# A change to a kernel

A Trainium2 kernel in raw Bass. Each change is traced through the code before it is run; then its result is given, and at the end why.

## The inputs

From the reference program:

~~~python
D_MODEL = 1024
BATCH = 1
SEQ = 512
DEPTH = 1
SB_HEADS = 8
SB_HEAD_DIM = 64
SB_WIDTH = SB_HEADS * SB_HEAD_DIM
MLA_HEADS = 8
MLA_NOPE_DIM = 64
MLA_ROPE_DIM = 32
MLA_V_DIM = 64
MLA_Q_RANK = 384
MLA_KV_RANK = 256
MLA_WIDTH = MLA_HEADS * MLA_V_DIM
MLA_QK_DIM = MLA_NOPE_DIM + MLA_ROPE_DIM
Q_BLOCK = 128
ROPE_BASE = 10000.0
EPS = 1e-6
SPLITS = (SB_WIDTH, SB_WIDTH, SB_WIDTH, SB_WIDTH,
          MLA_Q_RANK, MLA_KV_RANK, MLA_ROPE_DIM, MLA_WIDTH,
          D_MODEL, D_MODEL)
IN_WIDTH = int(sum(SPLITS))
SPLIT_POINTS = tuple(int(v) for v in np.cumsum(SPLITS)[:-1])
PLE_DIM = 256
MIX_WIDTH = D_MODEL
GDN_WIDTH = D_MODEL // 2
GDN_HEAD_DIM = 128
GDN_HEADS = GDN_WIDTH // GDN_HEAD_DIM
FOX_WIDTH = MIX_WIDTH - GDN_WIDTH
FOX_HEAD_DIM = 64
FOX_HEADS = FOX_WIDTH // FOX_HEAD_DIM
CONV_WIDTH = 4
CHUNK = 64
D_FF = -(-8 * D_MODEL // (3 * 256)) * 256
IN_SIZES = [3 * GDN_WIDTH, GDN_WIDTH, GDN_HEADS, GDN_HEADS, 3 * FOX_WIDTH, FOX_HEADS]
def setup_inputs(seed=0):
    out = dict(first_inputs(seed))
    for name, value in second_inputs(seed + 1).items():
        if name != "x":
            out[name + "_2"] = value
    return out
def setup_inputs(seed=0):
    import zlib
    import numpy as np
    out = dict(_drawn_inputs(seed))
    spreads = {}
    factors = {'b_ada': 7.882,
     'norm_gain': 8.0,
     'q_norm_gain': 8.0,
     'w_uq': 5.191,
     'kv_norm_gain': 8.0,
     'ple_norm_w_2': 3.625}
    for name, (base, spread) in spreads.items():
        noise = np.random.default_rng([zlib.crc32(name.encode()), seed]).standard_normal(out[name].shape)
        drawn = base * np.exp(spread * noise) if base else spread * noise
        out[name] = __import__('jax').numpy.asarray(drawn.astype(out[name].dtype))
    for name, factor in factors.items():
        out[name] = (out[name] * factor).astype(out[name].dtype)
    return out
~~~

## The kernel

This version passes the check below. Parts that the changes do not touch are left out, as marked.

~~~python
import math
from contextlib import ExitStack
import concourse.bass as bass
import numpy as np
from concourse import mybir
F32 = mybir.dt.float32
F32R = mybir.dt.float32r
I32 = mybir.dt.int32
BF16 = mybir.dt.bfloat16
ALU = mybir.AluOpType
ACT = mybir.ActivationFunctionType
AX = mybir.AxisListType
S = 512
D = 1024
NB = D // 128
EPS = 1e-6
NEG = -float(2 ** 100)
FFB = 22
EXPLN = "natural_log_exp_and_others"
SILU = "silu_and_others"
O_IDENT, O_NIDENT, O_ONES, O_NONES, O_TRI, O_COL = 0, 128, 256, 384, 512, 640
NCST = 648
R_MC, R_MS, R_MG = (128 * i for i in range(3))
NRC = 384
G_LM, G_LT = 0, 640
NGC = 768
V_NG, V_BA, V_AN, V_FN, V_PN, V_LN = 0, 8, 32, 40, 48, 56
V_QN, V_KN, V_GN, V_CV = 64, 67, 69, 70
V_DT, V_FB, V_AL, V_N1 = 118, 119, 120, 121
NVEC = 129
def chunks():
# ... lines 32 to 48 left out
    for j in range(FFB):
        out += [("gt", j, 8, 128), ("up", j, 8, 128)]
    for m in range(NB):
        out += [("dn", 3 * m, 8, 128), ("dn", 3 * m + 1, 8, 128), ("dn", 3 * m + 2, 6, 128)]
    out += [("pg", i, 8, 128) for i in range(8)]
    return out
def build(nc, w_all, cst_d, rc_d, gc_d, rm_d, vec_d, x_d, c_d, pos_d, ada_d, p_d, out_d, dump=None):
    PLAN = chunks()
# ... lines 57 to 61 left out
    with top:
        def sem(n):
            return top.enter_context(nc.semaphore(n))
        queue = {e: [] for e in "SGATV"}
        done = {e: sem("s_" + n) for e, n in zip("GATV", ("pool", "act", "pe", "dve"))}
        count = {e: 0 for e in "GATV"}
        def op(e, fn, *waits, inc=True):
            queue[e].append((waits, fn, inc))
            if inc:
                count[e] += 1
                return (done[e], count[e])
            return None
        def V(fn, *w): return op("V", fn, *w)
        def A(fn, *w): return op("A", fn, *w)
        def G(fn, *w): return op("G", fn, *w)
        def T(fn, *w, inc=False): return op("T", fn, *w, inc=inc)
        dsem = {}
        def DMA(name, dst, src, *w):
            if name not in dsem:
                dsem[name] = [sem("d_" + name), 0]
            d = dsem[name]
            d[1] += 16
            s = d[0]
            queue["S"].append((w, lambda e: e.dma_start(dst, src).then_inc(s, 16), False))
            return (s, d[1])
# ... lines 87 to 108 left out
        def GDMA(name, dst, src, *w):
            s = sem("d_" + name)
            queue["G"].append((w, lambda e: e.dma_start(dst, src).then_inc(s, 16), False))
            return (s, 16)
        def sb(stack, name, shape, dt=F32):
            return stack.enter_context(nc.sbuf_tensor(name, shape, dt))
        PB = [top.enter_context(nc.psum_tensor(f"pb{i}", [128, 512], F32)) for i in range(8)]
        free = [[] for _ in range(8)]
        cst = sb(top, "cst", [128, NCST])
        vec = sb(top, "vec", [128, NVEC])
        xT = sb(top, "xT", [128, NB, S])
        NRAW, NHL, LOOK = 3, 4, 2
        raw = sb(top, "raw", [128, NRAW, 1024])
# ... lines 122 to 127 left out
        rsb = sb(top, "rsb", [128, S])
        tmpf = sb(top, "tmpf", [128, 2, S])
        mod = sb(top, "mod", [128, 24])
        sc8 = sb(top, "sc8", [128, 16])
        epsc = sb(top, "epsc", [128, 5])
        t_cst = DMA("cst", cst[:, :], cst_d)
# ... lines 134 to 136 left out
        def cb(o):
            return cst[:, o:o + 128]
        def fr(ap):
            return ap.bitcast(F32)
        def vc(i, p0=0, p1=128):
            return vec[p0:p1, i:i + 1]
# ... lines 143 to 152 left out
        class Stream:
            def __init__(self):
                self.dma, self.cv, self.next = 0, 0, 0
                self.tok, self.conv = {}, {}
                self.rawfree = [[] for _ in range(NRAW)]
                self.hlfree = [[] for _ in range(NHL)]
                self.hl = 0
            def load(self, i):
                if i != self.dma or i >= len(PLAN):
                    return
                self.dma += 1
                _, _, kb, n = PLAN[i]
                r = i % NRAW
                src = w_all[OFF[i]:OFF[i] + 128 * kb * n].rearrange("(p n) -> p n", p=128)
                self.tok[i] = DMA(f"raw{r}", raw[:, r, 0:kb * n], src, *self.rawfree[r])
            def convert(self, upto):
                while self.cv < min(upto, len(PLAN)):
# ... lines 170 to 180 left out
                    src = raw[:, r, 0:w]
                    hi, lo = whi[:, h, 0:w], wlo[:, h, 0:w]
                    th = A(lambda e, a=hi, b=src: e.activation(a, b, ACT.Copy), self.tok[i], *self.hlfree[h])
                    tl = V(lambda e, a=lo, b=src, c=fr(hi): e.tensor_tensor(a, b, c, ALU.subtract),
                           th, *self.hlfree[h])
                    self.rawfree[r] = [th, tl]
                    self.load(i + NRAW)
                    self.conv[i] = (h, tl, hi.rearrange("p (k n) -> p k n", k=kb),
                                    lo.rearrange("p (k n) -> p k n", k=kb))
            def get(self, name, idx, look=LOOK):
                while PLAN[self.next][0] == "ada":
                    self.next += 1
                i = self.next
                assert PLAN[i][:2] == (name, idx), (PLAN[i], name, idx)
                self.next += 1
                self.convert(i + 1 + look)
                h, tl, hi, lo = self.conv.pop(i)
                return hi, lo, tl, h
        st = Stream()
        gate_tok = []
        def ada_gate(w, i, tw):
            t = V(lambda e: e.tensor_tensor_reduce(out=gjunk[0][:, :], in0=w, in1=gcb[0][:, :], scale=1.0, scalar=0.0,
                                                   op0=ALU.mult, op1=ALU.add, accum_out=mod[:, i:i + 1]),
                  tw, *gcb[1], *gate_tok[-1:])
            gate_tok.append(t)
            return t
        gjunk, gcb = [None], [None, []]
        def mm3(out, lh, ll, rh, rl, start, stop, *w):
            T(lambda e: e.matmul(out, lh, rl, start=start, stop=False, skip_group_check=True), *w)
            T(lambda e: e.matmul(out, ll, rh, start=False, stop=False, skip_group_check=True))
            return T(lambda e: e.matmul(out, lh, rh, start=False, stop=stop, skip_group_check=True), inc=True)
        def project(name, idx, m, bank, act, n0=0, kbs=None, start=True, stop=True, chunk=None, order=None, ktok=None):
            hi, lo, tw, slot = chunk or st.get(name, idx)
            ah, al, at_ = act
            kbs = list(kbs or range(hi.shape[1]))
            qs_ = list(order or range(len(kbs)))
            for q in qs_:
                k, first = kbs[q], q == qs_[0]
                w = [at_[k]]
                if first:
                    w += [tw] + (free[bank] if start else [])
                t = mm3(PB[bank][0:m, :], hi[:, q, n0:n0 + m], lo[:, q, n0:n0 + m], ah[:, k, :], al[:, k, :],
                        start and first, stop and q == qs_[-1], *w)
                if ktok is not None:
# ... lines 225 to 227 left out
        def group(items):
            return [(st.get(name, idx, look=0), m, bank) for name, idx, m, bank in items]
        def project_group(chs, act, order=range(8)):
# ... lines 231 to 233 left out
            for k in order:
                for (hi, lo, tw, slot), m, bank in chs:
                    w = [at_[k]] + ([tw] + free[bank] if k == order[0] else [])
                    t = mm3(PB[bank][0:m, :], hi[:, k, 0:m], lo[:, k, 0:m], ah[:, k, :], al[:, k, :],
                            k == order[0], k == order[-1], *w)
                    if k == order[-1]:
# ... lines 240 to 243 left out
        def project_nat(name, count_, kper, banks, act):
            ah, al, at_ = act
            last = count_ * kper - 1
            for c in range(count_):
                hi, lo, tw, slot = st.get(name, c)
                for q in range(kper):
                    k = c * kper + q
                    for t in range(4):
                        cs = slice(128 * t, 128 * t + 128)
                        w = [at_[k], tw] + (free[banks[t]] if k == 0 else [])
                        tok = mm3(PB[banks[t]][:, :], ah[:, k, cs], al[:, k, cs], hi[:, q, :], lo[:, q, :],
                                  k == 0, k == last, *w)
                st.hlfree[slot] = [tok]
            return tok
        def split(f, hi, lo, tf, *w):
            th = A(lambda e: e.activation(hi, f, ACT.Copy), tf, *w)
            return V(lambda e: e.tensor_tensor(lo, f, fr(hi), ALU.subtract), th, tf, *w)
        sqfree = [[], []]
        sqn = [0]
        def square_in(src, first, tsrc, *w):
            i = sqn[0] % 2
            sqn[0] += 1
            dst = ssq[:, :] if first else sq[:, i, :]
            ts = A(lambda e: e.activation(dst, src, ACT.Square), tsrc, *w, *([] if first else sqfree[i]))
            if not first:
                prev = square_in.tok
                ts = V(lambda e: e.tensor_tensor(ssq[:, :], ssq[:, :], dst, ALU.add), ts, prev)
                sqfree[i] = [ts]
            square_in.tok = ts
            return ts
        ssq_read = [[]]
        def rsqrt_rows(bank, n, eps_n, dst, tsrc, bias=0.0, src=None, *w, more=None):
            src = ssq[:, :] if src is None else src
            tm = T(lambda e: e.matmul(PB[bank][:, :], ones, src, start=True, stop=more is None), tsrc, *free[bank], inc=True)
            if more:
                tm = T(lambda e: e.matmul(PB[bank][:, :], ones, more[0], start=False, stop=True), more[1], inc=True)
            tl = A(lambda e: e.activation(dst, PB[bank][:, :], ACT.Ln, bias=eps_n, scale=1.0 / n), tm, *w)
            free[bank] = [tl]
            te = A(lambda e: e.activation(dst, dst, ACT.Exp, scale=-0.5, bias=bias), tl)
            return te, tm
        def last_square(src, tsrc):
            i = sqn[0] % 2
            sqn[0] += 1
            return (sq[:, i, :], A(lambda e: e.activation(sq[:, i, :], src, ACT.Square), tsrc, *sqfree[i])), i
        def fence():
            return [(done[e], count[e]) for e in "GATV" if count[e]]
        def norm_split(gcol, te, tok_x, hhi, hlo, hfree, rs=None, then=None):
            rs = rsb[:, :] if rs is None else rs
            toks, reads = [], []
            fb = [[], []]
            for b in range(NB):
                t = tmpf[:, b % 2, :]
                tf = V(lambda e, t=t, b=b: e.scalar_tensor_tensor(t, xT[:, b, :], gcol(b), rs, ALU.mult, ALU.mult),
                       te, tok_x[b], *fb[b % 2], *hfree)
                reads.append(tf)
                tl = split(t, hhi[:, b, :], hlo[:, b, :], tf, *hfree)
                fb[b % 2] = [tl]
                toks.append(tl)
                if b == 0 and then:
                    then()
# ... lines 304 to 310 left out
        def preload(name, *w):
            queue["A"].append((w, lambda e: e.preload_act_table_set(name), False))
        ple = nc.dram_tensor("ple_scratch", (D, S), F32, kind="Internal").ap()
        one = ExitStack()
        with one:
            zs = sb(one, "zs", [128, 8, S])
            cosk, sink = (sb(one, n, [128, S]) for n in ("cosk", "sink"))
            krs = sb(one, "krs", [96, S])
            gbt = sb(one, "gbt", [128, NB, S])
            hhi = sb(one, "hhi", [128, NB, S], F32R)
            hlo = sb(one, "hlo", [128, NB, S], F32R)
            gst = ExitStack()
            cbt = sb(gst, "cbt", [128, D])
# ... lines 324 to 328 left out
            adab = sb(pre, "adab", [128, 8, D])
# ... lines 330 to 334 left out
            t_pos = GDMA("pos", posi[:, :], pos_d.to_broadcast([128, S]))
            t_x = [DMA(f"x{b}", xT[:, b, :], x_d[b * 128:b * 128 + 128, :]) for b in range(NB)]
            t_p = DMA("p", pf[:, :, :], p_d.rearrange("(a p) n -> p a n", p=128))
            for i in range(NRAW):
                st.load(i)
            def ada_rows(n):
                return ada_d[128 * (n // 2) + 1024 * (n % 2):128 * (n // 2) + 1024 * (n % 2) + 128, :]
            t_ada = [DMA(f"ada{n}", adab[:, n, :], ada_rows(n)) for n in range(8)]
            t = G(lambda e: e.tensor_copy(ang[:, :], posi[:, :]), t_pos)
            t = G(lambda e: e.tensor_scalar(ang[:, :], ang[:, :], cst[:, O_COL:O_COL + 1], None, ALU.mult), t, t_cst)
            parts, rest = [], 2 * math.pi
            for _ in range(4):
                q = 2.0 ** (math.floor(math.log2(rest)) - 11)
                parts.append(math.floor(rest / q) * q)
                rest -= parts[-1]
            for step_ in (2048.0, 1.0):
                t = G(lambda e, s_=step_: e.tensor_scalar(rn[:, :], ang[:, :], 1 / (2 * math.pi * s_), 12582912.0,
                                                          ALU.mult, ALU.add), t)
                t = G(lambda e: e.tensor_scalar(rn[:, :], rn[:, :], 12582912.0, None, ALU.subtract), t)
                for pt in parts:
                    t = G(lambda e, k=-step_ * pt: e.tensor_scalar(rk[:, :], rn[:, :], k, None, ALU.mult), t)
                    t = G(lambda e: e.tensor_tensor(ang[:, :], ang[:, :], rk[:, :], ALU.add), t)
            lim = float(np.float32(3.1415925))
            t_ang = G(lambda e: e.tensor_scalar(ang[:, :], ang[:, :], lim, -lim, ALU.min, ALU.max), t)
            preload(EXPLN)
            for b in range(NB):
                i = b % 2
                ts = A(lambda e, b=b, i=i: e.activation(sq[:, i, :], xT[:, b, :], ACT.Square), t_x[b], *sqfree[i])
                tm = T(lambda e, b=b, i=i: e.matmul(PB[7][:, :], ones, sq[:, i, :], start=b == 0, stop=b == 7),
                       ts, t_cst, inc=True)
                sqfree[i] = [tm]
            tl = A(lambda e: e.activation(rsb[:, :], PB[7][:, :], ACT.Ln, bias=eps_c, scale=1.0 / D), tm, t_eps)
            te = A(lambda e: e.activation(rsb[:, :], rsb[:, :], ACT.Exp, scale=-0.5), tl)
            free[7] = [tl]
            t_xr = [V(lambda e, b=b: e.tensor_tensor(xT[:, b, :], xT[:, b, :], rsb[:, :], ALU.mult), te, t_x[b])
                    for b in range(NB)]
            tpl = [split(pf[:, k, :], phi[:, k, :], plo[:, k, :], t_p) for k in range(2)]
            gjunk[0], gcb[0], gcb[1] = junk, cbt, [t_c]
            t_ple = []
            for i in range(2):
                ch = st.get("pp", i, 2 - i)
                for q in range(4):
                    m = 4 * i + q
                    b = m % 4
                    tp = project(None, None, 128, b, (phi, plo, tpl), n0=128 * q, chunk=ch)
                    te = A(lambda e, m=m, b=b: e.activation(zs[:, m, :], PB[b][:, :], ACT.Copy, scale=0.5), tp, t_rc)
                    free[b] = [te]
                    t_ple.append(DMA("ple", ple[128 * m:128 * m + 128, :], zs[:, m, :], te))
            t_ple = t_ple[-1]
            t_bc = V(lambda e: e.tensor_scalar(sc8[:, 0:8], vec[:, V_BA + 8:V_BA + 16], 1.0, None, ALU.add), t_vec)
            th, fb, t_xused = [], [[], []], []
            chs = group([("sbq", 0, 128, 0)])
            for b in range(NB):
                if b == 3:
                    chs += group([("sbq", i, 128, i) for i in range(1, 4)])
                for n in (2 * b, 2 * b + 1):
                    t = V(lambda e, n=n: e.tensor_tensor_reduce(
                        out=junk[:, :], in0=adab[:, n % 8, :], in1=cbt[:, :], scale=1.0, scalar=0.0, op0=ALU.mult,
                        op1=ALU.add, accum_out=mod[:, n // 2 + 8 * (n % 2):n // 2 + 8 * (n % 2) + 1]),
                        t_ada[n], t_c, *gate_tok[-1:])
                    gate_tok.append(t)
                    if n < 8:
                        t_ada.append(DMA(f"ada{8 + n}", adab[:, n, :], ada_rows(8 + n), t))
                t1 = V(lambda e, b=b: e.tensor_tensor(mod[:, b:b + 1], mod[:, b:b + 1], vc(V_BA + b), ALU.add), t, t_vec)
                t2 = V(lambda e, b=b: e.scalar_tensor_tensor(sc8[:, b:b + 1], mod[:, 8 + b:9 + b], sc8[:, b:b + 1],
                                                             vc(V_NG + b), ALU.add, ALU.mult), t, t_bc)
                y = tmpf[:, b % 2, :]
                tf = V(lambda e, y=y, b=b: e.tensor_scalar(y, xT[:, b, :], sc8[:, b:b + 1], mod[:, b:b + 1],
                                                           ALU.mult, ALU.add), t1, t2, t_xr[b], *fb[b % 2])
                t_xused.append(tf)
                tl = split(y, hhi[:, b, :], hlo[:, b, :], tf)
                fb[b % 2] = [tl]
                th.append(tl)
            h1 = (hhi, hlo, th)
            if dump: dump("h1", [(hhi, "r")], DMA, fence, emit)
            def drain(g):
                for _ in g:
                    pass
            def step(g, n=1):
                for _ in range(n):
                    next(g, None)
            ring = [0]
            def nextbank(n=4):
                b = ring[0] % n
                ring[0] += 1
                return b
            preload(SILU)
            ts = A(lambda e: e.activation(sink[:, :], ang[:, :], ACT.Sin), t_ang, t_rc)
            tc = A(lambda e: e.activation(rn[:, :], ang[:, :], ACT.Abs), t_ang)
            t_cos = A(lambda e: e.activation(cosk[:, :], rn[:, :], ACT.Sin, scale=-1.0, bias=hpi_c), tc, t_eps)
            preload(EXPLN)
            t_rope = V(lambda e: e.tensor_scalar(sink[:, :], sink[:, :], cst[:, O_COL + 1:O_COL + 2], None, ALU.mult), ts)
            f_pre = fence()
            pre.close()
            gax = xT
            LEN = [512, 384, 256, 128]
            BK = [0, 1, 2, 1]
            BO = [0, 0, 0, 384]
            SO = [0, 512, 1024, 896]
            THIRDS = ((0, 512), (1, 512), (2, 256))
            qs = 96 ** -0.5
            SWAP = [(i + 16) % 32 for i in range(32)]
            rope_free, rope_pool = [[*fb[0], *fb[1]], [t_xr[-1]]], []
            ropes, square_reads = [0], {}
            tga, tgb, tzs, tcq = [None] * 8, [None] * 8, [None] * 8, [None] * 5
            late = {}
            def rope(bank, dst, tp, *w):
                i = ropes[0] % 2
                ropes[0] += 1
                buf = (tmpf, sq)[i]
                if i:
                    w0 = (*sqfree[0], *sqfree[1])
                else:
                    w0 = ()
                x, r0, r1 = PB[bank][64:96, :], buf[64:96, 0, :], buf[64:96, 1, :]
                t1 = V(lambda e: e.stream_shuffle(r0, x, SWAP), tp, *rope_free[i], *w0)
                t2 = V(lambda e: e.tensor_tensor(r1, x, cosk[64:96, :], ALU.mult), tp, t_cos, *rope_free[i], *w0)
                t1 = V(lambda e: e.tensor_tensor(r0, r0, sink[64:96, :], ALU.mult), t1, t_rope)
                t3 = G(lambda e: e.tensor_tensor(dst, r0, r1, ALU.add), t1, t2, *rope_pool, *w)
                rope_free[i] = [t3]
                rope_pool[:] = [t3]
                if i:
                    sqfree[0], sqfree[1] = [t3], [t3]
                return t2, t3
            def latent_norm(lo_, n_, g_, rk):
                te, tm = rsqrt_rows(6, rk, eps_c, rsb[:, :], square_in.tok, 0.0, None, *t_xr, *(late["rsb"] if lo_ else []))
                ssq_read[0] = [tm]
                for m in range(n_):
                    k = lo_ + m
                    tcq[k] = V(lambda e, k=k, g=g_ + m: e.scalar_tensor_tensor(
                        gbt[:, k, :], gbt[:, k, :], vc(g), rsb[:, :], ALU.mult, ALU.mult), te, square_reads[k])
                late["rsb"] = [tcq[lo_ + n_ - 1]]
            def filler_a():
# ... lines 468 to 477 left out
                tp = project("kr", 0, 96, 7, h1)
                t2, late["kr"] = rope(7, krs[64:96, :], tp)
                free[7] = [t2]
                yield
                latent_norm(3, 2, V_KN, 256)
# ... lines 483 to 487 left out
                for m in range(6):
                    b = 0 if m == 4 else 7
                    tp = project("ga", m, 128, b, h1)
                    tga[m] = V(lambda e, m=m, b=b: e.tensor_copy(gax[:, m, :], PB[b][:, :]), tp, t_xused[m])
                    free[b] = [tga[m]]
                    yield
                tps = [project("ga", m, 128, b, h1) for m, b in ((6, 0), (7, 3))]
                yield
                for m, b in ((6, 0), (7, 3)):
                    tga[m] = A(lambda e, m=m, b=b: e.activation(gax[:, m, :], PB[b][:, :], ACT.Copy), tps[m - 6], t_xused[m])
                    free[b] = [tga[m]]
            fa = filler_a()
            t_oa = [None] * 4
            with ExitStack() as s1:
# ... lines 502 to 514 left out
                def evac_q(m, b, tp):
                    for r in range(2):
                        te = A(lambda e, b=b, m=m, r=r: e.activation(
                            qp[64 * r:64 * r + 64, 2 * m + r, :], PB[b][64 * r:64 * r + 64, :], ACT.Copy, scale=0.125),
                            tp, *f_pre)
                        tqp.append(te)
                    free[b] = [te]
# ... lines 522 to 530 left out
                for t_ in range(4):
                    te = A(lambda e, t_=t_: e.activation(sbv[:, t_, :], PB[3 + t_][:, :], ACT.Copy), tp, *f_pre)
                    free[3 + t_] = [te]
                t_sbv = te
# ... lines 535 to 537 left out
                def sb_qk(h):
                    z = 3 * (h % 2)
                    for kb in (0, 1, 3, 2):
                        n, o = LEN[kb], BO[kb]
                        out = PB[z + BK[kb]][:, o:o + n]
                        T(lambda e, out=out, kb=kb, first=kb != 3: e.matmul(
                            out, kp[:, h // 2, 128 * kb:128 * kb + 128], qp[:, h, 128 * kb:512],
                            start=first, stop=False, skip_group_check=True), tqp[h], tz[h % 2], tkp[h // 2], *free[z + BK[kb]])
                        tqk[h] = T(lambda e, out=out: e.matmul(out[:, 0:128], identB, msB, start=False, stop=False,
                                                               skip_group_check=True), t_rc, inc=True)
                def sb_pre(h):
                    z, i = 3 * (h % 2), h % 2
                    for b, n in THIRDS:
                        t1 = V(lambda e, b=b, n=n: e.tensor_scalar(sp[:, i, 512 * b:512 * b + n], PB[z + b][:, 0:n], 40.0,
                                                                   None, ALU.min), tqk[h], *use[i])
                    t1 = A(lambda e: e.activation(sp[:, i, :], sp[:, i, :], ACT.Exp), t1)
                    t1 = A(lambda e: e.activation(sp[:, i, :], sp[:, i, :], ACT.Ln, bias=one_c), t1)
                    tln[h] = t1
                def sb_pre2(h):
                    z, i, t1 = 3 * (h % 2), h % 2, tln[h]
                    for b, n in THIRDS:
                        v = sp[:, i, 512 * b:512 * b + n]
                        t2 = V(lambda e, b=b, n=n, v=v: e.tensor_tensor(v, PB[z + b][:, 0:n], v, ALU.max), t1)
                    tmx[h] = t2
                    t3 = A(lambda e: e.activation(sph[:, :], sp[:, i, :], ACT.Copy), t2, *useh[0])
                    t4 = V(lambda e: e.tensor_tensor(spl[:, 1024:], sp[:, i, 1024:], fr(sph[:, 1024:]), ALU.subtract), t3,
                           *useh[0])
                    t3 = G(lambda e: e.tensor_tensor(spl[:, 0:896], sp[:, i, 0:896], fr(sph[:, 0:896]), ALU.subtract),
                           t3, tz[1], *rope_pool, *useh[0])
                    tsp[h] = (t3, t4)
# ... lines 568 to 590 left out
                def sb_pv(pr, tw):
                    for kb in range(4):
                        for i in range(2):
                            tk = T(lambda e, kb=kb, i=i: e.matmul(
                                PB[6][64 * i:64 * i + 64, 128 * kb:512],
                                sbv[:, kb, 128 * pr + 64 * i:128 * pr + 64 * i + 64],
                                sp[:, i, SO[kb]:SO[kb] + LEN[kb]], start=kb == 0, stop=kb == 3, skip_group_check=True),
                                *tw, t_sbv, *free[6], inc=kb == 3)
                    use[0], use[1] = [tk], [tk]
                    te = V(lambda e: e.tensor_copy(qp[:, 2 * pr, :], PB[6][:, :]), tk, tqk[2 * pr], tqk[2 * pr + 1])
                    free[6] = [te]
                    t_oa[pr] = te
# ... lines 603 to 642 left out
            step(fa)
            tcl = [split(gbt[:, k, :], chi[:, k, :], clo[:, k, :], tcq[k], *f1) for k in range(5)]
            cact = (chi, clo, tcl)
            drain(fa)
# ... lines 647 to 649 left out
            for h in range(8):
# ... lines 651 to 653 left out
                tp = project(None, None, 96, b, cact, n0=96 * (h % 3), chunk=ch)
                te = A(lambda e, h=h, b=b: e.activation(qc[0:64, h, :], PB[b][0:64, :], ACT.Copy), tp, *f1)
                t2, t3 = rope(b, qc[64:96, h, :], tp, *f1)
                free[b] = [te, t2]
                tqc.append((te, t3))
            ch = st.get("uk", 0)
            for p_ in range(4):
                b = nextbank()
                tp = project(None, None, 128, b, (chi[:, 3:5, :], clo[:, 3:5, :], tcl[3:5]), n0=128 * p_, chunk=ch)
                t1 = A(lambda e, p_=p_, b=b: e.activation(kc[0:64, 2 * p_, :], PB[b][0:64, :], ACT.Copy, scale=qs), tp, *f1)
                t2 = V(lambda e, p_=p_, b=b: e.tensor_scalar(kc[0:64, 2 * p_ + 1, :], PB[b][64:128, :], qs, None, ALU.mult),
                       tp, *f1)
                free[b] = [t1, t2]
                tkc.append((t1, t2))
            hi, lo, tw, slot = st.get("uv", 0)
            for t_ in range(4):
                cs = slice(128 * t_, 128 * t_ + 128)
                b = 3 + t_
                for k in range(2):
                    tok = mm3(PB[b][:, :], chi[:, 3 + k, cs], clo[:, 3 + k, cs], hi[:, k, :], lo[:, k, :],
                              k == 0, k == 1, tw, tcl[3 + k], *free[b])
                t_vb = A(lambda e, t_=t_, b=b: e.activation(vb[:, t_, :], PB[b][:, :], ACT.Copy), tok, *f1)
                free[b] = [t_vb]
            st.hlfree[slot] = [tok]
# ... lines 678 to 680 left out
            def filler_b():
                for m in range(8):
# ... lines 683 to 687 left out
                    if m == 2:
                        preload(SILU)
                        for k in range(8):
                            tga[k] = A(lambda e, k=k: e.activation(gax[:, k, :], gax[:, k, :], ACT.Tanh, scale=0.5), tga[k])
                        preload(EXPLN)
                    if m == 7:
                        late["gb"] = tp
                        t_oh.extend(split(zs[:, k, :], hhi[:, k, :], hlo[:, k, :], tzs[k], kt[k]) for k in range(4))
                    yield
                for i in range(4):
                    ch = st.get("wa", i)
                    for q in range(2):
                        m = 2 * i + q
                        b = 7 if m < 5 else m - 5
                        tp = project(None, None, 128, b, (hhi, hlo, t_oh), n0=128 * q, chunk=ch)
                        tga[m] = V(lambda e, m=m, b=b: e.scalar_tensor_tensor(gax[:, m, :], gax[:, m, :], 1.0, PB[b][:, :],
                                                                              ALU.add, ALU.mult), tp, tga[m])
                        free[b] = [tga[m]]
                        yield
            QB, QO = [1, 2, 1, 0], [384, 0, 0, 0]
            QN = [128, 256, 384, 512]
            PO = [896, 1024, 512, 0]
            def softmax_attention(pfx, scr, f0, q_of, k_of, tq_of, v_all, tv, combine, fill, cbias=None):
                P = sb(scr, pfx + "P", [128, 1280])
                PT = sb(scr, pfx + "PT", [128, 2, 1280])
# ... lines 713 to 716 left out
                def qk(h):
# ... lines 718 to 729 left out
                    for qi in (3, 2, 0, 1):
                        d = P[:, PO[qi]:PO[qi] + QN[qi]]
                        if cbias:
                            tm = V(lambda e, s_=src[qi], qi=qi, d=d: e.tensor_tensor_reduce(
                                out=d, in0=s_, in1=cb_[:, 0:QN[qi]], scale=1.0, scalar=-3.0e38, op0=ALU.add, op1=ALU.max,
                                accum_out=nm[:, i, qi:qi + 1]), tk, tcb, *state["P"])
                        else:
# ... lines 737 to 741 left out
                    for qi in (3, 2, 0, 1):
                        d = P[:, PO[qi]:PO[qi] + QN[qi]]
                        te = A(lambda e, s_=d if cbias else src[qi], qi=qi, d=d: e.activation(
                            d, s_, ACT.Exp, bias=nm[:, i, qi:qi + 1], accum_out=rs[:, i, qi:qi + 1]), tm2, *state["P"])
                    for b in range(3):
                        free[b] = [tm] if cbias else [te]
# ... lines 748 to 751 left out
                def turn(h):
                    toks = []
                    for kb, b, o in ((0, 3, 0), (1, 4, 0), (3, 4, 384), (2, 6, 0)):
# ... lines 755 to 762 left out
                        if kb == 3 or (cbias and kb == 0):
                            te = A(lambda e, dd=dd, ss=ss: e.activation(dd, ss, ACT.Copy), tk, *state["PT"])
                        else:
                            te = V(lambda e, dd=dd, ss=ss: e.tensor_copy(dd, ss), tk, *state["PT"])
# ... lines 767 to 770 left out
                def pv(pr, toks):
                    for kb in range(4):
                        for i in range(2):
                            tk = T(lambda e, kb=kb, i=i: e.matmul(
                                PB[5][64 * i:64 * i + 64, 128 * kb:512],
                                v_all[:, kb, 128 * pr + 64 * i:128 * pr + 64 * i + 64],
                                PT[:, i, SO[kb]:SO[kb] + LEN[kb]], start=kb == 0, stop=kb == 3, skip_group_check=True),
                                *toks, *tv, *free[5], inc=kb == 3)
                    state["PT"] = [tk]
                    free[5] = [combine(pr, 5, tk)]
# ... lines 781 to 793 left out
            def comb(pr, bank, tk):
                tzs[4 + pr] = V(lambda e: e.tensor_tensor(zs[:, 4 + pr, :], zs[:, 4 + pr, :], PB[bank][:, :], ALU.mult),
                                tk, tzs[4 + pr])
                r = tzs[4 + pr]
                if "gb" in late:
                    while late["oh"] <= pr:
                        k = 4 + late["oh"]
                        t_oh.append(split(zs[:, k, :], hhi[:, k, :], hlo[:, k, :], tzs[k], late["gb"]))
                        late["oh"] += 1
                return r
# ... lines 804 to 812 left out
            s5 = ExitStack()
            mhi = sb(s5, "mhi", [128, NB, S], F32R)
            mlo = sb(s5, "mlo", [128, NB, S], F32R)
            t_gate = V(lambda e: e.tensor_tensor(mod[:, 16:24], mod[:, 16:24], vec[:, V_BA + 16:V_BA + 24], ALU.add),
                       gate_tok[-1])
            t_gate = V(lambda e: e.tensor_scalar(mod[:, 16:24], mod[:, 16:24], 0.5, None, ALU.mult), t_gate)
            preload(SILU)
            tmg = []
            t_x = []
            for i in range(4):
                ch = st.get("wb", i)
                for q in range(2):
                    m, b = 2 * i + q, nextbank()
                    tgb[m] = A(lambda e, m=m: e.activation(gbt[:, m, :], gbt[:, m, :], ACT.Tanh, scale=0.5), tgb[m])
                    tp = project(None, None, 128, b, (hhi[:, 4:8, :], hlo[:, 4:8, :], t_oh[4:8]), n0=128 * q, chunk=ch)
                    t1 = V(lambda e, m=m, b=b: e.scalar_tensor_tensor(gbt[:, m, :], gbt[:, m, :], 1.0, PB[b][:, :],
                                                                      ALU.add, ALU.mult), tp, tgb[m])
                    free[b] = [t1]
                    t1 = V(lambda e, m=m: e.tensor_tensor(gbt[:, m, :], gbt[:, m, :], gax[:, m, :], ALU.add), t1, tga[m])
                    t_x.append(GDMA(f"xx{m}", xT[:, m, :], x_d[m * 128:m * 128 + 128, :], t1))
                    tmg.append(split(gbt[:, m, :], mhi[:, m, :], mlo[:, m, :], t1, *f2))
            if dump: dump("merged", [(gbt, "f")], DMA, fence, emit)
            ssq2 = sb(s5, "ssq2", [128, S])
            t_g12 = V(lambda e: e.tensor_tensor(sc8[:, 8:16], vec[:, V_N1:V_N1 + 8], vec[:, V_AN:V_AN + 8], ALU.mult), t_vec)
            preload(EXPLN)
            tx1 = []
            chs = [(st.get("wo", m), 128, 4 + m) for m in range(2)]
            tps = project_group(chs, (mhi, mlo, tmg))
            for m in range(8):
# ... lines 842 to 845 left out
                tx = V(lambda e, m=m, b=b: e.scalar_tensor_tensor(
                    xT[:, m, :], PB[b][:, :], mod[:, 16 + m:17 + m], xT[:, m, :], ALU.mult, ALU.add), tp, t_x[m], t_gate)
                free[b] = [tx]
                tx1.append(tx)
                tq = square_in(xT[:, m, :], m == 0, tx, *(ssq_read[0] if m == 0 else []))
                i = sqn[0] % 2
                sqn[0] += 1
                d2 = ssq2[:, :] if m == 0 else sq[:, i, :]
                tq2 = A(lambda e, m=m, d2=d2: e.activation(d2, xT[:, m, :], ACT.Square, scale=vc(V_N1 + m)), tx,
                        *(f2 if m == 0 else sqfree[i]))
                if m:
                    tq2 = V(lambda e, d2=d2: e.tensor_tensor(ssq2[:, :], ssq2[:, :], d2, ALU.add), tq2, t_pr2)
                    sqfree[i] = [tq2]
                t_pr2 = tq2
            if dump: dump("x1", [(xT, "f")], DMA, fence, emit)
            tc = V(lambda e: e.scalar_tensor_tensor(ssq2[:, :], ssq[:, :], EPS, ssq2[:, :], ALU.mult, ALU.add), tq, tq2)
            te12, tmc = rsqrt_rows(7, D, eps2_c, sq[:, 0, :], tc, 0.0, ssq2[:, :], *sqfree[0])
            tmr = T(lambda e: e.matmul(PB[6][:, :], ones, ssq[:, :], start=True, stop=True), tq, *free[6], inc=True)
# ... lines 864 to 874 left out
        hs = ExitStack()
        hhi = sb(hs, "hhi2", [128, NB, S], F32R)
        hlo = sb(hs, "hlo2", [128, NB, S], F32R)
        rmk = sb(hs, "rmk", [96, S])
        lg = sb(hs, "lg", [96, S])
# ... lines 880 to 882 left out
        t_rm = GDMA("rmk", rmk[:, :], rm_d, *f3)
        th, reads = norm_split(lambda b: sc8[:, 8 + b:9 + b], te12, [(t_g12)] * 8, hhi, hlo, f3, sq[:, 0, :],
                               lambda: chs.extend(group([("fq", 2, 128, 2)])))
        tl = A(lambda e: e.activation(rsb[:, :], PB[6][:, :], ACT.Ln, bias=eps_c, scale=1.0 / D), tmr, *late["rsb"])
        free[6] = [tl]
        t_r1 = A(lambda e: e.activation(rsb[:, :], rsb[:, :], ACT.Exp, scale=-0.5), tl)
        sqfree[0] = [reads[-1]]
        ssq_read[0] = [tmr]
        h2 = (hhi, hlo, th)
        if dump: dump("h2", [(hhi, "r")], DMA, fence, emit)
        tps = project_group(chs, h2)
        s1c = cst[0:96, O_COL + 2:O_COL + 3]
        t1 = V(lambda e: e.tensor_tensor(pr_[:, 0:1], vc(V_DT, 0, 96), vc(V_FB, 0, 96), ALU.add), t_vec, *f3)
        ta = A(lambda e: e.activation(pr_[:, 1:2], vc(V_AL, 0, 96), ACT.Exp), *f3)
        ta = V(lambda e: e.tensor_scalar(pr_[:, 1:2], pr_[:, 1:2], -1.0, None, ALU.mult), ta)
        t1 = V(lambda e: e.tensor_scalar(rowt[0:96, :], PB[3][0:96, :], pr_[:, 0:1], s1c, ALU.add, ALU.mult), t1, tps[0], *f3)
        free[3] = [t1]
        t2 = V(lambda e: e.tensor_scalar(lg[:, :], rowt[0:96, :], 40.0, None, ALU.min), t1)
        t2 = A(lambda e: e.activation(lg[:, :], lg[:, :], ACT.Exp), t2)
        t2 = A(lambda e: e.activation(lg[:, :], lg[:, :], ACT.Ln, bias=one_c[0:96, :]), t2)
# ... lines 903 to 931 left out
        def conv(m, b, tp):
            i = m % 2
            x = cbuf[:, i, :]
            te = A(lambda e: e.activation(x[:, 3:S + 3], PB[b][:, :], ACT.Copy), tp, *cfree[i], *f3)
            free[b] = [te]
            y = gq[:, m, :]
            t = V(lambda e: e.tensor_scalar(y, x[:, 3:S + 3], vc(V_CV + 4 * m + 3), None, ALU.mult), te, tz, *f3)
            for j in range(3):
                t = V(lambda e, j=j: e.scalar_tensor_tensor(y, x[:, j:S + j], vc(V_CV + 4 * m + j), y, ALU.mult, ALU.add), t)
            cfree[i] = [t]
            tgq[m] = t
        def filler_q():
            for m in range(12):
                b = 7
                tp = project("gqkv", m, 128, b, h2)
                conv(m, b, tp)
                yield
# ... lines 949 to 954 left out
        def make_q(h):
            r0, i = 64 * (h % 2), h % 2
            tqz[h] = V(lambda e: e.tensor_copy(qz[r0:r0 + 64, i, :], fqo[r0:r0 + 64, h // 2, :]), tz0, tf_[h // 2],
                       *([texq[h - 2]] if h > 1 else []))
        def make_cb(h):
            tk = T(lambda e: e.matmul(PB[6][:, :], ident[:, 64 + h:65 + h].to_broadcast([128, 128]), rowt[:, :],
                                      start=True, stop=True), t_row, t4, *free[6], inc=True)
            cbtok[h] = A(lambda e: e.activation(cbt2[:, h % 2, :], PB[6][:, :], ACT.Copy, scale=-1.0), tk, *cbias_used[h % 2])
            free[6] = [cbtok[h]]
        def cbias(what, h, tok):
            if what == "get":
                return cbt2[:, h % 2, :], cbtok[h]
            if what == "used":
                texq[h] = tok
                if h < 7:
                    make_cb(h + 1)
            if what == "done":
                cbias_used[h % 2] = [tok]
                if h < 7:
                    make_q(h + 1)
        tfo = []
        def comb2(pr, bank, tk):
            te = A(lambda e: e.activation(fqo[:, pr, :], PB[bank][:, :], ACT.Copy), tk, tqz[2 * pr], tqz[2 * pr + 1])
            tfo.append(te)
            return te
# ... lines 980 to 994 left out
        def l2_square(m):
            i = m % 2
            tsq[m] = A(lambda e: e.activation(sq[:, i, :], gq[:, m, :], ACT.Square), tgq[m], *sqfree[i])
        def l2_norm(m):
            i, b = m % 2, 4 + m % 4
            te, tm = rsqrt_rows(b, 1, eps_c, tmpf[:, i, :], tsq[m], dk_c if m < 4 else 0.0, sq[:, i, :], *l2free[i])
            sqfree[i] = [tm]
            if m < 6:
                l2_square(m + 2)
            tgq[m] = V(lambda e: e.tensor_tensor(gq[:, m, :], gq[:, m, :], tmpf[:, i, :], ALU.mult), te)
            l2free[i] = [tgq[m]]
# ... lines 1006 to 1018 left out
        NT, X, QKT = (sb(ga_, n, [128, 4, S]) for n in ("NT", "X", "QKT"))
        st2 = sb(ga_, "st2", [128, 2, S])
        vn2 = sb(ga_, "vn2", [128, 2, S])
        EE = sb(ga_, "EE", [128, 4, 8])
        rso = sb(ga_, "rso", [128, 4, 4])
        Y, KBG = (sb(gb_, n, [128, 4, S]) for n in ("Y", "KBG"))
        nat = st2[:, 1, :].rearrange("p (a b) -> p a b", a=4)
        KDEC, VBN = gq[:, 4:8, :], gq[:, 8:12, :]
        pp_, sg_ = tmpf, ssq
        U, W = X, NT
        def hh(x, h, t_):
            return x[:, h, 128 * t_:128 * t_ + 128]
        def bc4(i, h):
            return cols[:, i, :, h:h + 1].to_broadcast([128, 4, 128])
        def v3(x):
            return x.rearrange("p (a b) -> p a b", a=4)
        def c3_(o, src=None):
            src = cst if src is None else src
            return src[:, o:o + 128].rearrange("p (a b) -> p a b", a=1).to_broadcast([128, 4, 128])
        gring = [0]
        def gbank():
            gring[0] += 1
            return gring[0] % 8
        def four(b, lhs, rhs, *w, start=True, stop=True):
            for t_ in range(4):
                tk = T(lambda e, t_=t_: e.matmul(PB[b][:, 128 * t_:128 * t_ + 128], lhs(t_), rhs(t_), start=start, stop=stop,
                                                 skip_group_check=True), *w, *(free[b] if start else []), inc=True)
            return tk
        def turn4(b, src, *w):
            for t_ in range(4):
                tk = T(lambda e, t_=t_: e.transpose(PB[b][:, 128 * t_:128 * t_ + 128], src(t_), ident), *w, *free[b], inc=True)
            return tk
# ... lines 1051 to 1067 left out
            def decays(h):
                b, egb = gbank(), (rsb, ssq)[h % 2]
                tk = T(lambda e: e.matmul(PB[b][:, :], ident[:, h:h + 1].to_broadcast([128, 128]), rowt[:, :],
                                          start=True, stop=False, skip_group_check=True), t_row, t4, *free[b], inc=True)
                teg[h] = A(lambda e: e.activation(egb[:, :], PB[b][:, :], ACT.Exp), tk, *egfree[h % 2])
                tee = V(lambda e: e.tensor_copy(EE[:, h, :].rearrange("p (a b) -> p a b", b=1),
                                                egb[:, :].rearrange("p (a b) -> p a b", b=64)[:, :, 63:64]),
                        teg[h], *f4)
                tdec[h] = [b, tee]
# ... lines 1077 to 1108 left out
            def turn_v(h):
                b = gbank()
                tk = turn4(b, lambda t_: hh(gq, 8 + h, t_), tgq[8 + h])
                tvn[h] = V(lambda e: e.tensor_tensor(v3(VBN[:, h, :]), v3(PB[b][:, :]), bc4(0, h), ALU.mult), tk, t_cols)
                free[b] = [tvn[h]]
            def turn_k(h):
                b = gbank()
                tk = turn4(b, lambda t_: hh(gq, 4 + h, t_))
                tkb[h] = V(lambda e: e.tensor_tensor(v3(KBG[:, h, :]), v3(PB[b][:, :]), bc4(1, h), ALU.mult),
                           tk, t_cols, *f4)
                tkd[h] = V(lambda e: e.tensor_tensor(v3(KDEC[:, h, :]), v3(PB[b][:, :]), bc4(2, h), ALU.mult),
                           tk, t_cols)
                free[b] = [tkd[h]]
            def turn_y(h):
                b = gbank()
                tk = turn4(b, lambda t_: hh(Y, h, t_), tY[h])
                tX[h] = A(lambda e: e.activation(X[:, h, :], PB[b][:, :], ACT.Copy), tk, *f4)
                free[b] = [tX[h]]
# ... lines 1127 to 1142 left out
            def level_p(lv, h):
                b, i = gbank(), h % 2
                tk = four(b, lambda t_: hh(NT, h, t_), lambda t_: hh(X, h, t_), tnt[h], tX[h])
                tP[h] = (V(lambda e: e.tensor_tensor(v3(pp_[:, i, :]), v3(PB[b][:, :]), c3_(G_LM + 128 * lv - 128, gcst),
                                                     ALU.mult), tk, t_gc, *pfree[i]), tk)
                free[b] = [tP[h][0]]
# ... lines 1149 to 1195 left out
        hhi = sb(hs, "hhi3", [128, NB, S], F32R)
        hlo = sb(hs, "hlo3", [128, NB, S], F32R)
# ... lines 1198 to 1204 left out
        def out_norm(t_):
            b = 4 + t_ % 2
            for h in range(4):
                ts = A(lambda e, h=h: e.activation(sq[:, t_ % 2, 128 * h:128 * h + 128], PB[b][:, 128 * h:128 * h + 128],
                                                   ACT.Square, accum_out=rso[:, t_, h:h + 1]), tgo[t_], *sqfree[t_ % 2], *f5)
            sqfree[t_ % 2] = [ts]
            t1 = A(lambda e: e.activation(rso[:, t_, :], rso[:, t_, :], ACT.Ln, bias=eps_c, scale=1.0 / 128), ts)
            t1 = A(lambda e: e.activation(rso[:, t_, :], rso[:, t_, :], ACT.Exp, scale=-0.5), t1)
            tg_nat[t_] = V(lambda e: e.tensor_tensor(
                v3(VBN[:, t_, :]), v3(PB[b][:, :]), rso[:, t_, :].rearrange("p (a b) -> p a b", b=1)
                .to_broadcast([128, 4, 128]), ALU.mult), t1)
            free[b] = [tg_nat[t_]]
        def out_turn(t_):
            b = 6 + t_ % 2
            tk = turn4(b, lambda h: VBN[:, t_, 128 * h:128 * h + 128], tg_nat[t_])
            c = slice(128 * t_, 128 * t_ + 128)
            tgate.append(V(lambda e: e.scalar_tensor_tensor(gzs[:, :, c], v3(PB[b][:, :]), vc(V_GN), gzs[:, :, c],
                                                            ALU.mult, ALU.mult), tk))
            free[b] = [tgate[-1]]
# ... lines 1224 to 1272 left out
        def residual(bank, m, tp, txs):
            tx = V(lambda e: e.tensor_tensor(xT[:, m, :], xT[:, m, :], PB[bank][:, :], ALU.add), tp, txs[m])
            free[bank] = [tx]
            if m == 7:
                return tx, last_square(xT[:, m, :], tx)
            return tx, square_in(xT[:, m, :], m == 0, tx, *(ssq_read[0] if m == 0 else []))
# ... lines 1279 to 1300 left out
        hhi = sb(hs, "hhi4", [128, NB, S], F32R)
        hlo = sb(hs, "hlo4", [128, NB, S], F32R)
# ... lines 1303 to 1305 left out
        th, reads = norm_split(lambda b: vc(V_FN + b), te, tx2, hhi, hlo, f6, None,
                               lambda: chs.extend(group([("up", 1, 128, 3)])))
# ... lines 1308 to 1328 left out
        hhi = sb(pl, "hhi5", [128, NB, S], F32R)
        hlo = sb(pl, "hlo5", [128, NB, S], F32R)
# ... lines 1331 to 1348 left out
        th, reads = norm_split(lambda b: vc(V_PN + b), te, tx3, hhi, hlo, f7, None,
                               lambda: chs.extend(group([("pg", 3, 128, 3)])))
# ... lines 1351 to 1413 left out
def blocks_of(w, cols, k0=0, kb=None):
    kb = w.shape[0] // 128 - k0 if kb is None else kb
    part = w[128 * k0:128 * (k0 + kb), cols]
    return np.ascontiguousarray(part.reshape(kb, 128, -1).transpose(1, 0, 2)).reshape(-1)
# ... lines 1418 to 1477 left out
    def put(at, x):
        n = x.size // 128
        v[:, at:at + n] = x.reshape(n, 128).T
# ... lines 1481 to 1495 left out
def layout(inputs):
    a = {k: np.asarray(v) for k, v in inputs.items()}
    cst, rc, gc, rm = constants()
    return {
        "w_all": weights(a), "cst_d": cst, "rc_d": rc, "gc_d": gc, "rm_d": rm, "vec_d": vectors(a),
        "x_d": np.ascontiguousarray(a["x"][0].T), "c_d": np.ascontiguousarray(a["c"]),
        "pos_d": np.ascontiguousarray(a["positions"]),
        "ada_d": np.ascontiguousarray(a["w_ada"][0].T[0:2048]), "p_d": np.ascontiguousarray(a["p_2"][0, 0].T),
    }
def kernel(**inputs):
    import concourse.bacc as bacc
    from concourse.bass_utils import run_bass_kernel_spmd
    nc = bacc.Bacc("TRN2", target_bir_lowering=False, num_devices=1)
    arrays = layout(inputs)
    args = [nc.dram_tensor(n, x.shape, mybir.dt.from_np(x.dtype), kind="ExternalInput").ap() for n, x in arrays.items()]
    out = nc.dram_tensor("out_d", (D, S), F32, kind="ExternalOutput").ap()
    build(nc, *args, out)
    r = run_bass_kernel_spmd(nc, [arrays], core_ids=[0])
    return np.ascontiguousarray(r.results[0]["out_d"].T).reshape(1, S, D)
~~~

## The check

Each version is built for the chip and then run in the instruction-level simulator with its race detector on. The run must end, and the outputs must be finite and agree with the reference within bounds. A version can fail by a data race, a semaphore race, a deadlock, NaN or inf, wrong values, a read of memory that it has not written, or a refusal by the build. The simulator fills memory that was never written with NaN and refuses most reads of bytes that still belong to an earlier tile.

## Change 1, to the kernel above

~~~diff
--- before.py
+++ after.py
@@ -382,7 +382,11 @@
                     t_ple.append(DMA("ple", ple[128 * m:128 * m + 128, :], zs[:, m, :], te))
             t_ple = t_ple[-1]
             t_bc = V(lambda e: e.tensor_scalar(sc8[:, 0:8], vec[:, V_BA + 8:V_BA + 16], 1.0, None, ALU.add), t_vec)
-            th, fb, t_xused = [], [[], []], []
+            th, fb, t_xused, thi = [], [[], []], [], []
+            def low(b):
+                y, hi, lo = tmpf[:, b % 2, :], hhi[:, b, :], hlo[:, b, :]
+                th.append(V(lambda e: e.tensor_tensor(lo, y, fr(hi), ALU.subtract), thi[b], t_xused[b]))
+                fb[b % 2] = [th[b]]
             chs = group([("sbq", 0, 128, 0)])
             for b in range(NB):
                 if b == 3:
@@ -399,12 +403,13 @@
                 t2 = V(lambda e, b=b: e.scalar_tensor_tensor(sc8[:, b:b + 1], mod[:, 8 + b:9 + b], sc8[:, b:b + 1],
                                                              vc(V_NG + b), ALU.add, ALU.mult), t, t_bc)
                 y = tmpf[:, b % 2, :]
-                tf = V(lambda e, y=y, b=b: e.tensor_scalar(y, xT[:, b, :], sc8[:, b:b + 1], mod[:, b:b + 1],
-                                                           ALU.mult, ALU.add), t1, t2, t_xr[b], *fb[b % 2])
+                tf = A(lambda e, y=y, b=b: e.activation(y, xT[:, b, :], ACT.Identity, scale=sc8[:, b:b + 1],
+                                                        bias=mod[:, b:b + 1]), t1, t2, t_xr[b], *fb[b % 2])
                 t_xused.append(tf)
-                tl = split(y, hhi[:, b, :], hlo[:, b, :], tf)
-                fb[b % 2] = [tl]
-                th.append(tl)
+                thi.append(A(lambda e, y=y, d=hhi[:, b, :]: e.activation(d, y, ACT.Copy), tf))
+                if b:
+                    low(b - 1)
+            low(NB - 1)
             h1 = (hhi, hlo, th)
             if dump: dump("h1", [(hhi, "r")], DMA, fence, emit)
             def drain(g):
~~~

### Trace

1. Diff, in order.
   - Hunk 1 adds list `thi` and function `low(b)`. `low(b)` issues one V subtract writing `hlo[:, b, :]` from `tmpf[:, b % 2, :]` and `hhi[:, b, :]`, appends to `th`, and sets `fb[b % 2]`.
   - Hunk 2 moves `tf` from V to A: `activation(y, xT[:, b, :], ACT.Identity, scale=sc8, bias=mod)`. `t_xused` then holds A tokens.
   - The `split` call goes. An A Copy into `hhi[:, b, :]` is recorded in `thi`, `low(b - 1)` runs when `b > 0`, and `low(NB - 1)` runs after the loop.
   - No buffer, bank, DMA semaphore or allocation is added.

2. Is the new `tf` operand set legal? Output and input are fp32 SBUF rows of 512. `scale` and `bias` are [128,1] fp32 slices. The Trainium skill's ScalarE page gives `func(scale * in + bias)`, with scale and bias as immediates or per-partition pointer operands. The value `xT*sc8 + mod` is that of the old `tensor_scalar` with `mult, add`, apart from one rounding instead of two, which is negligible.

3. Is Identity in the active table? `preload(EXPLN)` stands before this section, and `preload(SILU)` comes only after the loop. The same page says cheap functions such as copy and identity appear in every set. No missing table entry.

4. Are `tf`'s inputs complete? `t1` (V) writes `mod[:, b]`, `t2` (V) writes `sc8[:, b]`, and `t_xr[b]` (V) writes `xT[:, b, :]`. All three are in its waits, so the move to another engine is covered by the V semaphore. Later trips write `mod` columns `n // 2 + 8 * (n % 2)`: trip 1 writes columns 1 and 9 while A may be reading column 0. Bytes are disjoint. `t_gate` touches columns 16 to 23, and `t_g12` touches `sc8[:, 8:16]`. Disjoint again.

5. Slots of `tmpf`, by hand.
   - Trip 0: `fb[0]` is empty; A writes slot 0, then A copies to `hhi[0]` waiting `tf`. No `low`.
   - Trip 1: `fb[1]` is empty; A writes slot 1, copies; `low(0)` reads slot 0 and sets `fb[0] = [th[0]]`.
   - Trip 2: `tf` waits `fb[0]`, that is `low(0)`. `low(0)` waited `thi[0]`, so both readers of slot 0 are finished. Then `low(1)` sets `fb[1]`.
   - Trip 5: waits `th[3]`, set in trip 4. Right.
   - Trip 7: waits `th[5]`, set in trip 6; then `low(6)`, and after the loop `low(7)`.
   At every trip the needed entry exists when it is read, because `low(b-2)` was called at the end of trip `b-1`.

6. Does the A-to-A chain lean on queue order? `thi` has the wait `tf`, an explicit token, so the read of `y` after its write on ScalarE is semaphored. `low` waits `thi[b]` and `t_xused[b]`, covering both its operands. Two waits on one A semaphore at different values are simply both met.

7. Could the closures bind wrongly? In `low`, `y, hi, lo` are locals of each call, so each lambda keeps its own; they are computed from the first `hhi` and `hlo`, since `low` is called before the later rebinding. The `thi` lambda binds `y` and `d` as defaults, and `tf` binds `y` and `b`. No late binding.

8. Deadlock between A and V? V order in trip b: two reductions, `t1`, `t2`, then `low(b-1)`. A order: `tf(b)`, `thi(b)`. `tf(b)` needs V entries queued before `low(b-1)`, plus `low(b-2)` from the previous trip. `low(b-1)` needs `thi(b-1)`, which is ahead of `tf(b)` on A. Every edge points backwards in issue order. At `b == 3` the `group` conversions add A copies behind `thi(2)` and V subtracts behind `low(1)`; `low(2)` comes after them on V, waiting `thi(2)`, already ahead of those copies. The body of `convert` is partly left out, but its printed A and V calls wait on DMA, `hlfree` and each other only.

9. S queue: `ada8+n` DMAs wait V reductions, and raw loads from trip 3 wait the convert tokens. The reductions for n = 0 to 5 precede that group; rows 6 and 7 were loaded beforehand, and trip 4's row 8 was queued in trip 0. Could a raw load block a row that A or V needs in order to release it? Row 14, queued in trip 3, sits behind them, needs converts whose A predecessors are `tf(2)` and `thi(2)`, and is not needed before trip 7. No cycle.

10. Consumers of the changed tokens. `h1 = (hhi, hlo, th)`: `th[k]` is appended in order 0 to 7 and the list is full before `h1`. `project` waits `at_[k]`, a V token that implies `thi[k]`, so `hhi` is covered for TensorE. `rope_free` starts as `[*fb[0], *fb[1]]` = `th[6], th[7]`, which cover both `tmpf` slots, including A's reads.

11. `xT` reuse: is anyone relying on `tf` being on V? The V copies into `gax[:, m, :]` name `t_xused[m]`, and the A copies for 6 and 7 name it too. The order comes from that explicit wait. Parts of `filler_a` are left out, but these writers are printed. `sq` as the second rope buffer never depended on this section.

12. Removed names: `tl` was bound by the removed `split`; the printed later uses assign it first. `f_pre = fence()` counts all new A and V operations before `pre.close()`.

13. Weighing: no fault was met. The riskiest new access is A's write of `tmpf[:, b % 2, :]` over bytes V still subtracts from, closed by `*fb[b % 2]` with `fb[b % 2] = [th[b]]` in `low`; next is the reuse of `xT`, closed by `t_xused[m]`. The forecast is a pass.

Verdict before the run: it passes the check (chance of passing: 94 in 100).

### Result

The version passed the check.

## Why change 1 passed

A near version failed with a data race:

~~~text
RaceCondition: Single-core race (core 0)
WRITE(hlo5) without proper synchronization with prior op WRITE(adab) that updates d_ada4 to 16, but this WRITE only waited on d_ada4 >= 0. The prior op is SDMA packets on HWDGE queue of SP (qSPDynamicHW) engines 0,1,2,3,4,5,6,7,8,9,10,11,12,13,14,15 (#19 on engine 0).
Prior Instruction I-71 :  SP DMACopy out=[dt.float32@adab_set+4096:[[8192, 128], [1, 1024]]] in=[dt.float32@ada_d_set+262144:[[1024, 128], [1, 1024]]] queue=qSPDynamicHW mode=Copy oob_is_err=True cce_op=AluOpType.bypass single_packet=False ant_dge_precooked=True  update:S[d_ada4]+=16
[cut]
~~~

From that version to this one:

~~~diff
--- before.py
+++ after.py
@@ -385,6 +385,6 @@
             th, fb, t_xused, thi = [], [[], []], [], []
             def low(b):
-                y = tmpf[:, b % 2, :]
-                th.append(V(lambda e: e.tensor_tensor(hlo[:, b, :], y, fr(hhi[:, b, :]), ALU.subtract), thi[b], t_xused[b]))
+                y, hi, lo = tmpf[:, b % 2, :], hhi[:, b, :], hlo[:, b, :]
+                th.append(V(lambda e: e.tensor_tensor(lo, y, fr(hi), ALU.subtract), thi[b], t_xused[b]))
                 fb[b % 2] = [th[b]]
             chs = group([("sbq", 0, 128, 0)])
@@ -407,5 +407,5 @@
                                                         bias=mod[:, b:b + 1]), t1, t2, t_xr[b], *fb[b % 2])
                 t_xused.append(tf)
-                thi.append(A(lambda e, y=y, b=b: e.activation(hhi[:, b, :], y, ACT.Copy), tf))
+                thi.append(A(lambda e, y=y, d=hhi[:, b, :]: e.activation(d, y, ACT.Copy), tf))
                 if b:
                     low(b - 1)
~~~

The riskiest place is the name a stored lambda looks up. `op` does not call the lambda but stores it by `queue[e].append((waits, fn, inc))`, so each lambda runs later. By then `build` has rebound the names: `hhi = sb(hs, "hhi2", ...)` through `hlo = sb(pl, "hlo5", ...)`.

In this version `low` computes `y, hi, lo = tmpf[:, b % 2, :], hhi[:, b, :], hlo[:, b, :]` when it is called, long before the rebinding, and the A copy fixes its target with `d=hhi[:, b, :]`. Both therefore keep the first buffers.

The near version wrote `hlo[:, b, :]` and `fr(hhi[:, b, :])` inside the lambda in `low`, and `hhi[:, b, :]` inside the A lambda. Its message reports `WRITE(hlo5)` against the load of `adab` that raises `d_ada4`: the subtract went to the last buffer bearing the name `hlo`. That its bytes overlap `adab` follows from the reported conflict. Its waits are `thi[b], t_xused[b]`, which for `b` = 0 lead back only to the reductions of rows 0 and 1, and V first waits for the `d_ada4` token at the reduction of row 4 in trip 2, after `low(0)`; hence `d_ada4 >= 0`. That the A lambda of the near version likewise wrote to the last `hhi` follows from the same lookup; the message shown does not name it.

The deciding rule is Python's lookup of a closure name at call time, seen in the code and confirmed by the message. The slot reuse holds by `*fb[b % 2]`, and the reuse of `xT` by `t_xused[m]`.

On a chip. No chip run of this version is shown, and a pass in the simulator leaves that open.

The trace in hindsight. The forecast was right. Step 7 decided it: it fixes `y, hi, lo` as locals of each call, and `y` and `d` as defaults, ahead of the rebinding; the near version's run shows that exactly this was at stake. Recounted: columns 1 and 9 in trip 1, reductions 0 to 5 before the group, row 14 for trip 7, `th[6]` and `th[7]` at the end. Steps 8 and 9 rest partly on the left-out body of `convert`, and step 11 on partly left-out `filler_a`; the pass settles these for the simulator only.

To carry over. When operations are queued as lambdas and a buffer name is rebound later in the same function, check that each new lambda takes its access pattern from a local or a default fixed at queue time, not from the rebound name.
